# Later placement of attention, x·dt and decay steps in the "S" loop, and a pipelined gate-and-merge tail in the "O" loop

A Trainium2 kernel in raw Bass, reviewed for correctness before it was run.

## The reference

~~~python
import math
import jax, jax.numpy as jnp
from jax import lax
import numpy as np
D_MODEL = 2048
BATCH = 1
SEQ = 256
DEPTH = 1
CHUNK = 64
EPS = 1e-6
SSM_EXPAND = 2
D_INNER = SSM_EXPAND * D_MODEL
SSM_HEAD_DIM = 64
SSM_HEADS = D_INNER // SSM_HEAD_DIM
SSM_GROUPS = 8
SSM_HPG = SSM_HEADS // SSM_GROUPS
SSM_STATE = 128
SSM_CONV = 4
CONV_DIM = D_INNER + 2 * SSM_GROUPS * SSM_STATE
ATTN_HEAD_DIM = 128
ATTN_Q_HEADS = 16
ATTN_KV_HEADS = 4
ATTN_QPK = ATTN_Q_HEADS // ATTN_KV_HEADS
ATTN_SCALE = ATTN_HEAD_DIM ** -0.5
IDX_HEADS = 16
IDX_HEAD_DIM = 64
IDX_SCALE = (IDX_HEAD_DIM ** -0.5) * (IDX_HEADS ** -0.5)
TOPK_MAX = 256
Q_BLOCK = 128
N_BRANCHES = 2
D_FF = 2 * D_MODEL
FFN_CONV = 3
IN_SPLITS = (D_INNER, CONV_DIM, SSM_HEADS,
             ATTN_Q_HEADS * ATTN_HEAD_DIM, ATTN_KV_HEADS * ATTN_HEAD_DIM, ATTN_KV_HEADS * ATTN_HEAD_DIM,
             IDX_HEADS * IDX_HEAD_DIM, IDX_HEAD_DIM, IDX_HEADS,
             N_BRANCHES * D_MODEL)
D_IN_PROJ = sum(IN_SPLITS)
kernel_name = "hybrid_ssd_dsa_gated_sandwich"
def rmsnorm(x, g):
    x32 = x.astype(jnp.float32)
    y = x32 * lax.rsqrt(jnp.mean(x32 * x32, axis=-1, keepdims=True) + EPS)
    return (y * g.astype(jnp.float32)).astype(x.dtype)
def causal_dwconv(x, w, b):
    k = w.shape[0]
    length = x.shape[1]
    xp = jnp.pad(x, ((0, 0), (k - 1, 0), (0, 0)))
    y = b
    for i in range(k):
        y = y + xp[:, i:i + length] * w[i]
    return y
def split_in_proj(proj):
    offsets = [int(o) for o in np.cumsum(IN_SPLITS)[:-1]]
    return jnp.split(proj, offsets, axis=-1)
def ssd_chunked(x, dt, a, bm, cm):
    b, s = x.shape[:2]
    c = s // CHUNK
    x = x.reshape(b, c, CHUNK, SSM_GROUPS, SSM_HPG, SSM_HEAD_DIM)
    dt = dt.reshape(b, c, CHUNK, SSM_GROUPS, SSM_HPG)
    bm = bm.reshape(b, c, CHUNK, SSM_GROUPS, SSM_STATE)
    cm = cm.reshape(b, c, CHUNK, SSM_GROUPS, SSM_STATE)
    a_dt = dt * a
    xdt = x * dt[..., None]
    a_cs = jnp.cumsum(a_dt, axis=2)
    cs = jnp.moveaxis(a_cs, 2, -1)
    tri = jnp.tril(jnp.ones((CHUNK, CHUNK), dtype=bool))
    decay = jnp.exp(jnp.where(tri, cs[..., :, None] - cs[..., None, :], -jnp.inf))
    cb = jnp.einsum('bclgn,bcsgn->bcgls', cm, bm)
    y_diag = jnp.einsum('bcgls,bcgrls,bcsgrp->bclgrp', cb, decay, xdt)
    decay_to_end = jnp.exp(a_cs[:, :, -1:] - a_cs)
    states = jnp.einsum('bcsgn,bcsgr,bcsgrp->bcgrpn', bm, decay_to_end, xdt)
    chunk_decay = jnp.exp(a_cs[:, :, -1])
    def step(h, inp):
        st, dec = inp
        return h * dec[..., None, None] + st, h
    h0 = jnp.zeros((b, SSM_GROUPS, SSM_HPG, SSM_HEAD_DIM, SSM_STATE), dtype=states.dtype)
    _, h_in = lax.scan(step, h0, (jnp.moveaxis(states, 1, 0), jnp.moveaxis(chunk_decay, 1, 0)))
    h_in = jnp.moveaxis(h_in, 0, 1)
    y_off = jnp.einsum('bclgn,bcgrpn,bclgr->bclgrp', cm, h_in, jnp.exp(a_cs))
    return (y_diag + y_off).reshape(b, s, SSM_GROUPS, SSM_HPG, SSM_HEAD_DIM)
def ssd_mixer(z, xbc, dt_raw, conv_w, conv_b, dt_bias, a_log, d_skip, norm_g):
    b, s, _ = z.shape
    f32 = jnp.float32
    xbc = jax.nn.silu(causal_dwconv(xbc, conv_w, conv_b))
    xs, bm, cm = jnp.split(xbc, [D_INNER, D_INNER + SSM_GROUPS * SSM_STATE], axis=-1)
    xs = xs.reshape(b, s, SSM_GROUPS, SSM_HPG, SSM_HEAD_DIM).astype(f32)
    bm = bm.reshape(b, s, SSM_GROUPS, SSM_STATE).astype(f32)
    cm = cm.reshape(b, s, SSM_GROUPS, SSM_STATE).astype(f32)
    dt = jax.nn.softplus(dt_raw.astype(f32) + dt_bias.astype(f32)).reshape(b, s, SSM_GROUPS, SSM_HPG)
    a = -jnp.exp(a_log.astype(f32)).reshape(SSM_GROUPS, SSM_HPG)
    y = ssd_chunked(xs, dt, a, bm, cm)
    y = y + d_skip.astype(f32).reshape(SSM_GROUPS, SSM_HPG)[:, :, None] * xs
    y = y.reshape(b, s, D_INNER) * jax.nn.silu(z.astype(f32))
    yg = y.reshape(b, s, SSM_GROUPS, D_INNER // SSM_GROUPS)
    yg = yg * lax.rsqrt(jnp.mean(yg * yg, axis=-1, keepdims=True) + EPS)
    y = yg.reshape(b, s, D_INNER) * norm_g.astype(f32)
    return y.astype(z.dtype)
def dsa_mixer(q, k, v, q_idx, k_idx, w_idx):
    b, s, _ = q.shape
    f32 = jnp.float32
    top_k = min(TOPK_MAX, s // 4)
    nb = s // Q_BLOCK
    q = q.reshape(b, nb, Q_BLOCK, ATTN_KV_HEADS, ATTN_QPK, ATTN_HEAD_DIM)
    k = k.reshape(b, s, ATTN_KV_HEADS, ATTN_HEAD_DIM)
    v = v.reshape(b, s, ATTN_KV_HEADS, ATTN_HEAD_DIM)
    q_idx = q_idx.reshape(b, nb, Q_BLOCK, IDX_HEADS, IDX_HEAD_DIM)
    w_idx = w_idx.reshape(b, nb, Q_BLOCK, IDX_HEADS)
    k_idx32 = k_idx.astype(f32)
    key_pos = jnp.arange(s)
    def block(args):
        blk, qb, qib, wib = args
        qpos = blk * Q_BLOCK + jnp.arange(Q_BLOCK)
        limit = (qpos // CHUNK + 1) * CHUNK
        admissible = key_pos[None, :] < limit[:, None]
        rel = jax.nn.relu(jnp.einsum('bqhd,bkd->bqhk', qib.astype(f32), k_idx32))
        score = jnp.einsum('bqhk,bqh->bqk', rel, wib.astype(f32)) * IDX_SCALE
        score = jnp.where(admissible[None], score, -jnp.inf)
        top_val, top_idx = lax.top_k(score, top_k)
        valid = jnp.isfinite(top_val)
        kg = jax.vmap(lambda kb, ib: kb[ib])(k, top_idx)
        vg = jax.vmap(lambda vb, ib: vb[ib])(v, top_idx)
        logits = jnp.einsum('bqhgd,bqkhd->bqhgk', qb, kg).astype(f32) * ATTN_SCALE
        logits = jnp.where(valid[:, :, None, None, :], logits, -jnp.inf)
        p = jax.nn.softmax(logits, axis=-1).astype(vg.dtype)
        out = jnp.einsum('bqhgk,bqkhd->bqhgd', p, vg)
        return out.reshape(b, Q_BLOCK, ATTN_Q_HEADS * ATTN_HEAD_DIM)
    xs = (jnp.arange(nb), jnp.moveaxis(q, 1, 0), jnp.moveaxis(q_idx, 1, 0), jnp.moveaxis(w_idx, 1, 0))
    out = lax.map(block, xs)
    return jnp.moveaxis(out, 0, 1).reshape(b, s, ATTN_Q_HEADS * ATTN_HEAD_DIM)
def conv_ffn(h, w_up, conv_w, conv_b, w_down):
    u = causal_dwconv(h @ w_up, conv_w, conv_b)
    g, val = jnp.split(u, 2, axis=-1)
    return (jax.nn.gelu(g, approximate=True) * val) @ w_down
def setup_inputs(seed: int = 0) -> dict:
    key = jax.random.key(seed)
    ks = jax.random.split(key, 24)
    f32 = jnp.float32
    nrm = lambda k, shape, fan_in: jax.random.normal(k, shape, f32) * (fan_in ** -0.5)
    gain = lambda k: 1.0 + 0.02 * jax.random.normal(k, (DEPTH, D_MODEL), f32)
    dt0 = jnp.exp(jax.random.uniform(ks[9], (DEPTH, SSM_HEADS), f32) * (math.log(0.1) - math.log(0.001)) + math.log(0.001))
    dt_bias = dt0 + jnp.log(-jnp.expm1(-dt0))
    a_log = jnp.log(jax.random.uniform(ks[10], (DEPTH, SSM_HEADS), f32, 1.0, 16.0))
    return {
        "x": jax.random.normal(ks[0], (BATCH, SEQ, D_MODEL), f32),
        "norm_mix_pre": gain(ks[1]),
        "norm_mix_post": gain(ks[2]),
        "norm_ffn_pre": gain(ks[3]),
        "norm_ffn_post": gain(ks[4]),
        "w_in": nrm(ks[5], (DEPTH, D_MODEL, D_IN_PROJ), D_MODEL),
        "b_gate": 0.01 * jax.random.normal(ks[6], (DEPTH, N_BRANCHES * D_MODEL), f32),
        "conv_xbc_w": nrm(ks[7], (DEPTH, SSM_CONV, CONV_DIM), SSM_CONV),
        "conv_xbc_b": 0.01 * jax.random.normal(ks[8], (DEPTH, CONV_DIM), f32),
        "dt_bias": dt_bias,
        "a_log": a_log,
        "d_skip": 1.0 + 0.02 * jax.random.normal(ks[11], (DEPTH, SSM_HEADS), f32),
        "ssm_norm": 1.0 + 0.02 * jax.random.normal(ks[12], (DEPTH, D_INNER), f32),
        "w_ssm_out": nrm(ks[13], (DEPTH, D_INNER, D_MODEL), D_INNER),
        "w_attn_out": nrm(ks[14], (DEPTH, ATTN_Q_HEADS * ATTN_HEAD_DIM, D_MODEL), ATTN_Q_HEADS * ATTN_HEAD_DIM),
        "w_mix_out": nrm(ks[15], (DEPTH, D_MODEL, D_MODEL), D_MODEL),
        "w_up": nrm(ks[16], (DEPTH, D_MODEL, 2 * D_FF), D_MODEL),
        "conv_ffn_w": nrm(ks[17], (DEPTH, FFN_CONV, 2 * D_FF), FFN_CONV),
        "conv_ffn_b": 0.01 * jax.random.normal(ks[18], (DEPTH, 2 * D_FF), f32),
        "w_down": nrm(ks[19], (DEPTH, D_FF, D_MODEL), D_FF),
    }
def reference(x, norm_mix_pre, norm_mix_post, norm_ffn_pre, norm_ffn_post, w_in, b_gate,
              conv_xbc_w, conv_xbc_b, dt_bias, a_log, d_skip, ssm_norm, w_ssm_out, w_attn_out,
              w_mix_out, w_up, conv_ffn_w, conv_ffn_b, w_down):
    for l in range(DEPTH):
        h = rmsnorm(x, norm_mix_pre[l])
        proj = h @ w_in[l]
        z, xbc, dt_raw, q, k, v, q_idx, k_idx, w_idx, gate_logits = split_in_proj(proj)
        y_ssm = ssd_mixer(z, xbc, dt_raw, conv_xbc_w[l], conv_xbc_b[l], dt_bias[l], a_log[l],
                          d_skip[l], ssm_norm[l]) @ w_ssm_out[l]
        y_attn = dsa_mixer(q, k, v, q_idx, k_idx, w_idx) @ w_attn_out[l]
        g_ssm, g_attn = jnp.split(jax.nn.sigmoid(gate_logits + b_gate[l]), N_BRANCHES, axis=-1)
        merged = g_ssm * y_ssm + g_attn * y_attn
        x = x + rmsnorm(merged @ w_mix_out[l], norm_mix_post[l])
        h = rmsnorm(x, norm_ffn_pre[l])
        x = x + rmsnorm(conv_ffn(h, w_up[l], conv_ffn_w[l], conv_ffn_b[l], w_down[l]), norm_ffn_post[l])
    return x
_drawn_inputs = setup_inputs
def setup_inputs(seed=0):
    import zlib
    import numpy as np
    out = dict(_drawn_inputs(seed))
    spreads = {}
    factors = {'norm_mix_post': 3.354,
     'norm_ffn_pre': 3.55,
     'norm_ffn_post': 4.975,
     'b_gate': 8.0,
     'conv_xbc_b': 5.074,
     'd_skip': 5.215,
     'ssm_norm': 3.513,
     'conv_ffn_b': 7.095}
    for name, (base, spread) in spreads.items():
        noise = np.random.default_rng([zlib.crc32(name.encode()), seed]).standard_normal(out[name].shape)
        drawn = base * np.exp(spread * noise) if base else spread * noise
        out[name] = __import__('jax').numpy.asarray(drawn.astype(out[name].dtype))
    for name, factor in factors.items():
        out[name] = (out[name] * factor).astype(out[name].dtype)
    return out
~~~

## The kernel before

This version passed the check below.

Parts that the change does not touch are left out, as marked.

~~~python
from contextlib import ExitStack
import concourse.bass as bass
from concourse import mybir
F32 = mybir.dt.float32
F32R = mybir.dt.float32r
BF16 = mybir.dt.bfloat16
ALU = mybir.AluOpType
ACT = mybir.ActivationFunctionType
P = 128
T = 256
D = 2048
KT = D // P
D_INNER, D_FF = 4096, 4096
GROUPS, HPG, HEAD, STATE = 8, 8, 64, 128
HEADS = GROUPS * HPG
GX = D_INNER // GROUPS // P
QH, KVH = 16, 4
IDXH = 16
TOPK = 64
EPS = 1e-6
ATTN_SCALE = float(P) ** -0.5
IDX_SCALE = (64.0 ** -0.5) * (16.0 ** -0.5)
NONE = -1e30
TAKEN = -3e38
# ... lines 25 to 35 left out
PAR = {}
# ... lines 37 to 41 left out
PAR_ROWS = _at
PAR["skip"] = 5 * P
PAR_COLS = 5 * P + 32
HALF, TILE = {}, {}
# ... lines 46 to 51 left out
HALVES = _h
LEAD = 3
FIRST_LOADS, LOADS = 4, 2
MISC_Q = 3 + IDXH
MISC_S = 9
MISC_G = MISC_Q + GROUPS * MISC_S
MISC_M = MISC_G + GROUPS
PAR_LOADS = 14
# ... lines 60 to 73 left out
def build(nc, x, norm_mix_pre, norm_mix_post, norm_ffn_pre, norm_ffn_post, w_in, b_gate, conv_xbc_w,
# ... lines 75 to 77 left out
    with ctx:
        def sem(name):
            return ctx.enter_context(nc.semaphore(name))
        ARENA = 207 * 1024 + 512
        base = (nc.sbuf_base + 63) // 64 * 64
        ctx.enter_context(nc.sbuf_tensor("arena", [P, ARENA // 4], F32))
        K = 1024
# ... lines 85 to 91 left out
        RH, RY, RO, RG = 0, 32 * K, 96 * K, 128 * K
        RR = 160 * K
# ... lines 94 to 169 left out
        bank = [ctx.enter_context(nc.psum_tensor(f"bank{b}", [P, 512], F32)) for b in range(8)]
# ... lines 171 to 357 left out
        def _(act):
# ... lines 359 to 375 left out
            def split(i, per, c):
# ... lines 377 to 379 left out
                if not isinstance(i, int) or i * per + c >= 4:
                    act.wait_ge(half_used, i * per + (c - 3))
                act.activation(w_hi[:, c % 4, :, :], raw[:, slot, 2 * m:2 * m + 2, :], ACT.Copy).then_inc(hi_done, 1)
            def main_copy(i, halves, tiles, h, n, b):
                act.wait_ge(half_used, i * halves + (h + 1))
                if not isinstance(i, int) or i * tiles + n >= 2:
                    act.wait_ge(tile_out, i * tiles + (n - 1))
                act.activation(tmp[:, n % 2, :], bank[b][:, 0:T], ACT.Copy).then_inc(main_out, 1)
            for s in range(2):
                act.wait_ge(x_in[s], 16)
# ... lines 390 to 392 left out
            act.wait_ge(consts, 1)
            act.activation(eps[:, 4:6], eps[:, 2:4], ACT.Sqrt, scale=1.0 / D, bias=eps[:, 0:1]).then_inc(x_rms, 1)
            act.wait_ge(par_mm, 1)
            act.activation(par[:, 0:512], bank[6][:], ACT.Copy).then_inc(par_out, 1)
            act.wait_ge(par_mm, 2)
            act.activation(par[:, 512:PAR_ROWS], bank[7][:, 0:PAR_ROWS - 512], ACT.Copy).then_inc(par_out, 1)
            act.activation(par[:, 5 * P:PAR_COLS], bank[7][:, P:P + 32], ACT.Copy).then_inc(par_out, 1)
            act.wait_ge(par_out, 3)
            for h in range(LEAD):
                split(0, 0, h)
            for kt in range(KT):
                act.wait_ge(xt_mm, kt // 2 + 1)
                act.activation(h_t[:, kt, :], bank[kt // 2][:, kt % 2 * T:kt % 2 * T + T], ACT.Copy,
                               scale=col("mix_pre", kt)).then_inc(h_out, 1)
            act.wait_ge(small_in, 32)
            act.activation(small[:, 2:3], small[:, 1:2], ACT.Exp).then_inc(dt_step, 1)
            for p in range(9):
                for j in range(8):
                    h = 8 * p + j
                    split(0, 0, h + LEAD)
                    if p == 1 and j == 1:
                        act.wait_ge(dt_step, 3)
                        act.activation(dtv[:, 1, :], dtv[:, 0, :], ACT.Abs).then_inc(dt_step, 1)
                        act.wait_ge(dt_step, 4)
                        act.activation(dtv[:, 2, :], dtv[:, 1, :], ACT.Exp, scale=-1.0).then_inc(dt_step, 1)
                    if p == 1 and j == 3:
                        act.wait_ge(dt_step, 6)
# ... lines 420 to 435 left out
            H, N = HALF["S"], TILE["S"]
# ... lines 437 to 441 left out
            def attention_pt(i, a):
                act.wait_ge(misc_ready, i * MISC_S + (MISC_Q + (2, 6)[a]))
                act.activation(prob_t[:], misc[:, 0:3 * P], ACT.Copy).then_inc(misc_read, 1)
            def attention_hi(i, a):
                act.wait_ge(misc_ready, i * MISC_S + (MISC_Q + (3, 7)[a]))
                n = i * 2 + a
                dst = o_s[:, n, 0:T] if isinstance(n, int) else o_s[:, bass.ds(n, 1), 0:T].rearrange("p a t -> p (a t)")
                act.activation(dst, misc[:, 0:T], ACT.Copy).then_inc(o_hi, 1)
            def first_tap(i, k, tile):
                for t in range(2):
                    act.wait_ge(tile_out, i * 10 + (N + 2 * k + t + 1))
                    act.activation(cc[:, t, :], upad[:, t, 3:3 + T], ACT.Identity, scale=col("xbc_w", tile[t] + 3 * 48),
                                   bias=col("xbc_b", tile[t])).then_inc(tap_first, 1)
            def conv_tanh(i, k):
                for t in range(2):
                    act.wait_ge(taps, i * 6 + (2 * k + t + 1))
                    act.activation(th[:, t, :], cc[:, t, :], ACT.Tanh).then_inc(tanhs, 1)
            def z_tanh(i, k):
                for t in range(2):
                    act.wait_ge(tile_out, i * 10 + (N + 2 * k + t + 1))
                    act.activation(th[:, t, :], upad[:, t, 3:3 + T], ACT.Tanh, scale=0.5).then_inc(tanhs, 1)
            def decays(i, r):
                act.wait_ge(sums_ready, i * HPG + (r + 1))
                if r >= 2:
                    act.wait_ge(mt_done, i * HPG + (r - 1))
                act.activation(dec[:, r % 2, 0:T], sums[:, 0:T], ACT.Exp, bias=ncs_st[:, 0, r:r + 1])
                act.activation(dec[:, r % 2, T:3 * P], sums[:, T:3 * P], ACT.Exp,
                               bias=ncs_st[:, 1, r:r + 1]).then_inc(dec_done, 1)
            with act.Fori(0, GROUPS) as i:
                for j in range(40):
                    split(i, 40, H + j + LEAD)
                    if j == 2:
                        attention_exp(i, 0)
                    if j == 5:
                        attention_pt(i, 0)
                    if j == 8:
                        attention_hi(i, 0)
                        first_tap(i, 0, (i + 32, i + 40))
                    if j == 10:
                        conv_tanh(i, 0)
                    if j == 11:
                        attention_exp(i, 1)
                    if j == 13:
                        act.wait_ge(misc_ready, i * MISC_S + (MISC_Q + 5))
                        act.activation(cb[:], misc[:, 0:3 * P], ACT.Copy).then_inc(misc_read, 1)
                    if j == 15:
                        attention_pt(i, 1)
                    if j == 16:
                        first_tap(i, 1, (i * 4, i * 4 + 1))
                    if j == 18:
                        conv_tanh(i, 1)
                    if j == 19:
                        attention_hi(i, 1)
                    if j == 24:
                        first_tap(i, 2, (i * 4 + 2, i * 4 + 3))
                    if j == 26:
                        conv_tanh(i, 2)
                    if 21 <= j < 37 and j % 2 == 1:
                        decays(i, (j - 21) // 2)
                    if j == 32:
                        z_tanh(i, 3)
                    if j % 8 == 7:
                        k = j // 8
                        for t in range(2):
                            main_copy(i, 40, 10, H + j, N + 2 * k + t, (2 * k + t) % 5)
                z_tanh(i, 4)
            H, N = HALF["G"], TILE["G"]
            with act.Fori(0, GROUPS) as i:
                for j in range(16):
                    split(i, 16, H + j + LEAD)
                    if j < 4:
                        if j == 0:
                            act.wait_ge(gated, i * 4 + 4)
                        if j >= 2:
                            act.wait_ge(sq_added, i * 3 + 1)
                        act.activation(sq[:, j % 2, :], tile_of(y_raw, i * 4 + j), ACT.Square).then_inc(sq_done, 1)
                    if j == 7:
                        act.wait_ge(misc_ready, i + (MISC_G + 1))
                        act.activation(rms[:], misc[:, 0:T], ACT.Sqrt, scale=1.0 / 512,
                                       bias=eps[:, 0:1]).then_inc(misc_read, 1)
                    if 10 <= j < 14:
                        act.wait_ge(yn_done, i * 4 + (j - 9))
                        dst = y_s[:, bass.ds(i * 4 + (j - 10), 1), 0:T].rearrange("p a t -> p (a t)")
                        act.activation(dst, yn[:, j % 2, :], ACT.Copy).then_inc(yn_hi, 1)
                    if j % 8 == 7:
                        for t in range(2):
                            k = j // 8
                            main_copy(i, 16, 4, H + j, N + 2 * k + t, 2 * k + t)
            H, N = HALF["O"], TILE["O"]
            with act.Fori(0, 8) as i:
                for j in range(24):
                    split(i, 24, H + j + LEAD)
                    if j in (2, 4, 6, 8):
                        g = i * 2 + ((j - 2) // 4 * 16 + (j - 2) // 2 % 2)
                        act.activation(tile_of(gate, g), tile_of(gate, g), ACT.Tanh, scale=0.5,
                                       bias=col("gate_b", g)).then_inc(gate_tanh, 1)
                    if j in (15, 23):
                        for t in range(2):
                            n = 2 * (j // 16) + t
                            main_copy(i, 24, 4, H + j, N + n, n)
                for t in range(2):
                    act.wait_ge(yn_done, i * 2 + (33 + t))
                    dst = h_s[:, bass.ds(i * 2 + t, 1), 0:T].rearrange("p a t -> p (a t)")
                    act.activation(dst, yn[:, t, :], ACT.Copy, scale=0.5).then_inc(yn_hi, 1)
            H, N = HALF["M"], TILE["M"]
            def mix_turn(i):
                for j in range(16):
                    split(i, 16, H + j + LEAD)
                    if j % 8 == 7:
                        k = j // 8
                        for t in range(2):
                            main_copy(i, 16, 4, H + j, N + 2 * k + t, 2 * k + t)
                        for t in range(2):
                            n = 2 * k + t
                            act.wait_ge(tile_out, i * 4 + (N + n + 1))
                            act.wait_ge(sq_added, i * 4 + (24 + n - 1))
                            act.activation(sq[:, t, :], tile_of(mo, i * 4 + n), ACT.Square).then_inc(sq_done, 1)
            def x_out(g):
                for b in range(4):
                    act.wait_ge(xt2_mm, 4 * g + b + 1)
                    kt = 8 * g + 2 * b
                    act.activation(x2_t[:, kt:kt + 2, :].rearrange("p a t -> p (a t)"), bank[4 + b][:],
                                   ACT.Copy).then_inc(xt2_out, 1)
            for turns, g in (((0, 2), 0), ((2, 3), 1), ((3, 4), None)):
                with act.Fori(*turns) as i:
                    mix_turn(i)
                if g is not None:
                    x_out(g)
            def rms_of(use, scale):
                act.wait_ge(misc_ready, use + 1)
                act.activation(rms[:], misc[:, 0:T], ACT.Sqrt, scale=scale, bias=eps[:, 0:1]).then_inc(misc_read, 1)
            rms_of(MISC_M, 1.0 / D)
            for kt in range(KT):
# ... lines 575 to 578 left out
            for kt in range(KT):
                act.wait_ge(yn_done, 48 + kt + 1)
                act.activation(o_s[:, kt, 0:T], yn[:, kt % 2, :], ACT.Copy).then_inc(yn_hi, 1)
            H, N = HALF["U"], TILE["U"]
            def ffn_first(f, k):
                for t in range(2):
                    act.wait_ge(tile_out, f * 2 + (N + t + 1))
                    act.activation(fcc[:, t, :], fpad[:, k, t, 2:2 + T], ACT.Identity,
                                   scale=col("ffn_w", f + (2 * 64 + 32 * t)), bias=col("ffn_b", f + 32 * t)).then_inc(f_first, 1)
            def ffn_gelu(f):
                act.wait_ge(f_taps, f * 2 + 1)
                act.activation(fg[:], fcc[:, 0, :], ACT.Gelu_apprx_tanh).then_inc(f_gelu, 1)
            def ffn_hi(f):
                act.wait_ge(f_act, f + 1)
                dst = y_s[:, f, 0:T] if isinstance(f, int) else y_s[:, bass.ds(f, 1), 0:T].rearrange("p a t -> p (a t)")
                act.activation(dst, fa[:], ACT.Copy).then_inc(f_hi, 1)
            def ffn_turn(i, peeled):
                for k in range(2):
# ... lines 597 to 614 left out
            H, N = HALF["D"], TILE["D"]
            def down_turn(i, last):
                for k in range(2):
# ... lines 618 to 622 left out
                    for t in range(2):
                        n = 2 * k + t
                        act.wait_ge(tile_out, i * 4 + (N + n + 1))
                        act.wait_ge(sq_added, i * 4 + (56 + n - 1))
                        act.activation(sq[:, t, :], tile_of(dn, i * 4 + n), ACT.Square).then_inc(sq_done, 1)
            with act.Fori(0, 3) as i:
                down_turn(i, False)
            down_turn(3, True)
            rms_of(MISC_M + 2, 1.0 / D)
            for n in range(8):
                s, q = n % 2, n // 2
                act.wait_ge(out_mm, q + 1)
                act.activation(out_t[:, s, 512 * q:512 * q + 512], bank[4 * s + q][:], ACT.Copy).then_inc(out_copied, 1)
        @block.vector
        def _(dve):
            links = Links(dve, dve_link)
            link, linked = links.link, links.linked
            def lo(i, per, c):
                dve.wait_ge(hi_done, i * per + (c + 1))
                dve.tensor_tensor(w_lo[:, c % 4, :, :], raw[:, (c // 2) % 4, 2 * (c % 2):2 * (c % 2) + 2, :],
                                  w_hi[:, c % 4, :, :].bitcast(F32), ALU.subtract).then_inc(lo_done, 1)
            def evac(i, per, n, b, dst):
                dve.wait_ge(main_out, i * per + (n + 1))
                dve.tensor_tensor(dst, bank[b][:, T:2 * T], tmp[:, n % 2, :], ALU.add).then_inc(tile_out, 1)
            dve.wait_ge(skip_in, 16)
            dve.tensor_copy(par_rows[0:32, 5, :].rearrange("p (w c) -> p w c", w=2),
# ... lines 649 to 652 left out
            for s in range(2):
                dve.tensor_scalar(x_rows[:, s, :], x_rows[:, s, :], eps[:, 6 + s:7 + s], None,
                                  ALU.mult).then_inc(x_norm, 1)
            dve.wait_ge(par_out, 3)
            for name, n in (("xbc_w", 192), ("xbc_b", 48), ("gate_b", 32)):
                a = par[:, PAR[name]:PAR[name] + n]
                dve.tensor_scalar(a, a, 0.5, None, ALU.mult).then_inc(par_half, 1)
            for h in range(LEAD):
                lo(0, 0, h)
# ... lines 662 to 695 left out
            for p in range(9):
                for j in range(8):
# ... lines 698 to 715 left out
                    if 4 <= p < 8 and j % 2 == 1:
# ... lines 717 to 725 left out
                        dve.scalar_tensor_tensor(out=score[:, P:3 * P], in0=rel[:, c % 2, P:3 * P],
                                                 scalar=dw_tok[:, 1, 64 + c:65 + c], in1=score[:, P:3 * P],
                                                 op0=ALU.mult, op1=ALU.add).then_inc(scored, 1)
                    if p == 8 and j == 0:
                        dve.wait_ge(scored, IDXH)
# ... lines 731 to 758 left out
            H, N = HALF["S"], TILE["S"]
            def attention_logits(i, a):
# ... lines 761 to 766 left out
                dve.wait_ge(misc_read, use)
                dve.tensor_scalar(stats[:, 2:4], stats[:, 0:2], -1.0, None, ALU.mult).then_inc(lg_done, 1)
            def attention_norm(i, a):
                dve.wait_ge(exp_done, i * 2 + (a + 1))
# ... lines 771 to 773 left out
                dve.tensor_scalar(prob[:, P:3 * P], prob[:, P:3 * P], stats[:, 7:8], None,
                                  ALU.mult).then_inc(prob_done, 1)
            def attention_lo(i, a):
                n = i * 2 + a
                part = (lambda c: o_s[:, n, c:c + T]) if isinstance(n, int) else (
                    lambda c: o_s[:, bass.ds(n, 1), c:c + T].rearrange("p a t -> p (a t)"))
                dve.wait_ge(o_hi, i * 2 + (a + 1))
                dve.tensor_tensor(part(T), misc[:, 0:T], part(0).bitcast(F32), ALU.subtract).then_inc(misc_read, 1)
            def conv_taps(i, k, tile):
                mark = [0, 0]
# ... lines 784 to 796 left out
            def conv_silu(i, k, dsts):
                for t in range(2):
                    dve.wait_ge(tanhs, i * 10 + (2 * k + t + 1))
                    dve.scalar_tensor_tensor(out=dsts[t], in0=th[:, t, :], scalar=1.0, in1=cc[:, t, :],
                                             op0=ALU.add, op1=ALU.mult).then_inc(silus, 1)
            def z_silu(i, k):
                for t in range(2):
                    dve.wait_ge(tanhs, i * 10 + (2 * k + t + 1))
                    dve.scalar_tensor_tensor(out=zs[:, 2 * (k - 3) + t, :], in0=th[:, t, :], scalar=1.0,
                                             in1=upad[:, t, 3:3 + T], op0=ALU.add, op1=ALU.mult).then_inc(silus, 1)
            def gating(i, q):
                dve.wait_ge(silus, i * 10 + (7 + q))
                dve.wait_ge(y_out, i * 4 + (q + 1))
                dve.scalar_tensor_tensor(out=tile_of(y_raw, i * 4 + q), in0=yx[:, q, :], scalar=0.5, in1=zs[:, q, :],
                                         op0=ALU.mult, op1=ALU.mult).then_inc(gated, 1)
            def x_dt(i, half):
                dve.wait_ge(misc_ready, i * MISC_S + (MISC_Q + 8 + half))
                dve.wait_ge(staged_ssd, i + 1)
                dt4 = dt_st[:, :, 4 * half:4 * half + 4].rearrange("p s (r a) -> p s r a", a=1)
                dve.tensor_tensor(xdt[:, :, T * half:T * half + T].rearrange("p s (r c) -> p s r c", r=4),
                                  misc[:].rearrange("p (s r c) -> p s r c", s=2, r=4),
                                  dt4.to_broadcast([P, 2, 4, HEAD]), ALU.mult).then_inc(misc_read, 1)
            def weights_of_head(i, r):
                dve.wait_ge(dec_done, i * HPG + (r + 1))
                if r == 0:
                    dve.wait_ge(misc_read, i * MISC_S + (MISC_Q + 5))
                if r >= 2:
                    dve.wait_ge(y_mm, i * HPG + (r - 1))
                dve.tensor_tensor(mt[:, r % 2, :], dec[:, r % 2, :], cb[:], ALU.mult).then_inc(mt_done, 1)
            def y_tile(i, q):
                dve.wait_ge(y_mm, i * HPG + (2 * q + 2))
                dve.scalar_tensor_tensor(out=yx[:, q, :], in0=xc[:, q, :], scalar=col("skip", i * 4 + q),
                                         in1=y_ps[:, 0:T], op0=ALU.mult, op1=ALU.add).then_inc(y_out, 1)
            with dve.Fori(0, GROUPS) as i:
                links.enter(i, 0, 14)
                for j in range(40):
                    if j in (1, 10):
                        dve.wait_ge(misc_ready, i * MISC_S + (MISC_Q + (1 if j == 1 else 4)))
                    lo(i, 40, H + j + LEAD)
                    if j == 1:
                        attention_logits(i, 0)
                    if j == 3:
                        attention_norm(i, 0)
                    if j == 9:
                        attention_lo(i, 0)
                        conv_taps(i, 0, (i + 32, i + 40))
                    if j == 10:
                        attention_logits(i, 1)
                    if j == 11:
                        conv_silu(i, 0, (bc[:, 0, :], bc[:, 1, :]))
                    if j == 12:
                        attention_norm(i, 1)
                    if j == 17:
                        conv_taps(i, 1, (i * 4, i * 4 + 1))
                    if j == 19:
                        conv_silu(i, 1, (xc[:, 0, :], xc[:, 1, :]))
                        attention_lo(i, 1)
                    if j == 21:
                        x_dt(i, 0)
                    if j == 25:
                        conv_taps(i, 2, (i * 4 + 2, i * 4 + 3))
                    if j == 27:
                        conv_silu(i, 2, (xc[:, 2, :], xc[:, 3, :]))
                    if j == 29:
                        x_dt(i, 1)
                    if 22 <= j < 38 and j % 2 == 0:
                        weights_of_head(i, (j - 22) // 2)
                    if j in (26, 30, 34, 38):
                        y_tile(i, (j - 26) // 4)
                    if j == 33:
                        z_silu(i, 3)
                    if j in (34, 35):
                        gating(i, j - 34)
                    if j % 8 == 7:
                        k = j // 8
                        for t in range(2):
                            evac(i, 10, N + 2 * k + t, (2 * k + t) % 5, upad[:, t, 3:3 + T])
                z_silu(i, 4)
                gating(i, 2)
                gating(i, 3)
            links.leave(GROUPS)
            H, N = HALF["G"], TILE["G"]
            def scaled(dst_t, src, scale_col):
                dve.scalar_tensor_tensor(out=yn[:, dst_t, :], in0=src, scalar=scale_col, in1=rstd[:],
                                         op0=ALU.mult, op1=ALU.mult).then_inc(yn_done, 1)
            with dve.Fori(0, GROUPS) as i:
                links.enter(i, 0, 1)
                for j in range(16):
                    lo(i, 16, H + j + LEAD)
                    if j == 8:
                        dve.wait_ge(misc_read, i + (MISC_G + 1))
                        link(dve.reciprocal(rstd[:], rms[:]))
                        linked()
                    if 9 <= j < 13:
                        if j >= 11:
                            dve.wait_ge(y_split, i * 4 + (j - 10))
                        scaled((j + 1) % 2, tile_of(y_raw, i * 4 + (j - 9)), col("ssm_norm", i * 4 + (j - 9)))
                    if 10 <= j < 14:
                        dve.wait_ge(yn_hi, i * 4 + (j - 9))
                        part = lambda c: y_s[:, bass.ds(i * 4 + (j - 10), 1), c:c + T].rearrange("p a t -> p (a t)")
                        dve.tensor_tensor(part(T), yn[:, j % 2, :], part(0).bitcast(F32), ALU.subtract).then_inc(y_split, 1)
                    if j % 8 == 7:
                        for t in range(2):
                            k = j // 8
                            evac(i, 4, N + 2 * k + t, 2 * k + t, tile_of(gate, i * 4 + (2 * k + t)))
            links.leave(GROUPS)
            H, N = HALF["O"], TILE["O"]
            with dve.Fori(0, 8) as i:
                links.enter(i, 0, 4)
                for j in range(24):
                    lo(i, 24, H + j + LEAD)
                    if j in (15, 23):
                        b = j // 16
                        for t in range(2):
                            n = 2 * b + t
                            evac(i, 4, N + n, n, yn[:, t, :])
                        for t in range(2):
                            n = 2 * b + t
                            g = tile_of(gate, i * 2 + (16 * b + t))
                            dve.wait_ge(tile_out, i * 4 + (N + n + 1))
                            dve.wait_ge(gate_tanh, i * 4 + (n + 1))
                            link(dve.scalar_tensor_tensor(out=g, in0=g, scalar=1.0, in1=yn[:, t, :],
                                                          op0=ALU.add, op1=ALU.mult))
                        linked()
                for t in range(2):
                    dve.tensor_tensor(yn[:, t, :], tile_of(gate, i * 2 + t), tile_of(gate, i * 2 + (16 + t)),
                                      ALU.add).then_inc(yn_done, 1)
                for t in range(2):
                    dve.wait_ge(yn_hi, i * 2 + (33 + t))
                    part = lambda c: h_s[:, bass.ds(i * 2 + t, 1), c:c + T].rearrange("p a t -> p (a t)")
                    dve.scalar_tensor_tensor(out=part(T), in0=yn[:, t, :], scalar=0.5, in1=part(0).bitcast(F32),
                                             op0=ALU.mult, op1=ALU.subtract).then_inc(m_split, 1)
            links.leave(8)
            H, N = HALF["M"], TILE["M"]
            with dve.Fori(0, 4) as i:
                for j in range(16):
                    lo(i, 16, H + j + LEAD)
                    if j % 8 == 7:
                        for t in range(2):
                            k = j // 8
                            evac(i, 4, N + 2 * k + t, 2 * k + t, tile_of(mo, i * 4 + (2 * k + t)))
            dve.wait_ge(misc_read, MISC_M + 1)
            link(dve.reciprocal(rstd[:], rms[:]))
            linked()
            marks = []
            for kt in range(KT + 1):
                if kt < KT:
                    marks.append(link(dve.scalar_tensor_tensor(out=mo[:, kt, :], in0=mo[:, kt, :],
                                                               scalar=col("mix_post", kt), in1=rstd[:],
                                                               op0=ALU.mult, op1=ALU.mult)))
                if kt:
# ... lines 948 to 950 left out
                    dve.tensor_tensor(x2_t[:, kt - 1, :], x2_t[:, kt - 1, :], mo[:, kt - 1, :],
                                      ALU.add).then_inc(x2_done, 1)
            dve.wait_ge(misc_read, MISC_M + 2)
            link(dve.reciprocal(rstd[:], rms[:]))
            linked()
            for kt in range(KT + 1):
# ... lines 957 to 960 left out
                if kt:
                    dve.wait_ge(yn_hi, 48 + kt)
                    dve.tensor_tensor(o_s[:, kt - 1, T:2 * T], yn[:, (kt - 1) % 2, :], o_s[:, kt - 1, 0:T].bitcast(F32),
                                      ALU.subtract).then_inc(h2_split, 1)
            link(dve.memset(fpad[:, :, :, 0:2], 0.0))
            H, N = HALF["U"], TILE["U"]
# ... lines 967 to 981 left out
            def ffn_product(f):
                dve.wait_ge(f_gelu, f + 1)
                dve.wait_ge(f_taps, f * 2 + 2)
                dve.tensor_tensor(fa[:], fg[:], fcc[:, 1, :], ALU.mult).then_inc(f_act, 1)
            def ffn_lo(f):
                part = (lambda c: y_s[:, f, c:c + T]) if isinstance(f, int) else (
                    lambda c: y_s[:, bass.ds(f, 1), c:c + T].rearrange("p a t -> p (a t)"))
                dve.wait_ge(f_hi, f + 1)
                dve.tensor_tensor(part(T), fa[:], part(0).bitcast(F32), ALU.subtract).then_inc(act_split, 1)
            def ffn_turn(i, peeled):
                for k in range(2):
# ... lines 993 to 1012 left out
            H, N = HALF["D"], TILE["D"]
# ... lines 1014 to 1027 left out
            for kt in range(KT + 1):
# ... lines 1029 to 1032 left out
                if kt:
                    linked(marks[kt - 1])
                    dve.tensor_tensor(x2_t[:, kt - 1, :], x2_t[:, kt - 1, :], dn[:, kt - 1, :],
                                      ALU.add).then_inc(res_done, 1)
        @block.tensor
        def _(pe):
# ... lines 1039 to 1070 left out
            for p in range(9):
                if p >= 2:
                    pe.wait_ge(tile_out, 2 * p - 2)
                for j in range(8):
                    if p == 0:
# ... lines 1076 to 1078 left out
                    if (p, j) in ((2, 2), (3, 2)):
                        pe.wait_ge(tile_out, 2 * p)
                        if p == 3:
                            pe.wait_ge(misc_read, 2)
# ... lines 1083 to 1096 left out
                    if 4 <= p < 8 and j % 2 == 0:
                        c = 4 * (p - 4) + j // 2
                        t, r = c % 4 // 2, 64 * (c % 2)
                        pe.wait_ge(misc_read, 3 + c)
                        pe.wait_ge(tile_out, 2 * p)
                        q = q_idx[r:r + 64, (p - 1) % 2, t, :]
                        mm(misc[:, 0:P], q[:, 0:P], k_idx[r:r + 64, 0:P])
                        mm(misc[:, P:3 * P], q[:, P:T], k_idx[r:r + 64, :], False).then_inc(misc_ready, 1)
            with pe.Fori(0, 4) as i:
                for k in range(2):
                    pe.wait_ge(tile_out, i * 4 + (18 + 2 * k - 2))
                    for j in range(8):
                        half(i, 16, 72 + 8 * k + j, h_s, 2 * j, 2 * k, 2 * k + 1, j == 0)
            H, N = HALF["S"], TILE["S"]
# ... lines 1111 to 1133 left out
            def x_tok(i, half_):
# ... lines 1135 to 1140 left out
                last.then_inc(misc_ready, 1)
            def sums_of_head(i, r):
                if r == 0:
                    pe.wait_ge(staged_ssd, i + 1)
# ... lines 1145 to 1149 left out
                mm(sums[:, T:3 * P], ident_b[:], tri_b[:], False).then_inc(sums_ready, 1)
            def y_of_head(i, r):
                pe.wait_ge(mt_done, i * HPG + (r + 1))
                if r % 4 == 0:
                    pe.wait_ge(misc_read, i * MISC_S + (MISC_Q + 8 + r // 4))
                if r % 2 == 0 and r:
                    pe.wait_ge(y_out, i * 4 + r // 2)
                at = 64 * (r % 2)
                mm(y_ps[at:at + 64, 0:T], xdt[:, 0, HEAD * r:HEAD * r + HEAD], mt[:, r % 2, 0:T])
                mm(y_ps[at:at + 64, P:T], xdt[:, 1, HEAD * r:HEAD * r + HEAD], mt[:, r % 2, T:3 * P],
                   False).then_inc(y_mm, 1)
            with pe.Fori(0, GROUPS) as i:
                for k in range(5):
                    pe.wait_ge(tile_out, i * 10 + (N + 2 * k - (2 if k < 2 else 3)))
                    for m in range(8):
                        j = 8 * k + m
                        half(i, 40, H + j, h_s, 2 * m, 2 * k % 5, (2 * k + 1) % 5, m == 0)
                        if j == 0:
                            logits(i, 0)
                        if j == 4:
                            probs_t(i, 0)
                        if j == 7:
                            values(i, 0)
                        if j == 9:
                            logits(i, 1)
                        if j == 12:
                            c_b(i)
                        if j == 14:
                            probs_t(i, 1)
                        if j == 17:
                            values(i, 1)
                        if j == 20:
                            x_tok(i, 0)
                        if j == 28:
                            x_tok(i, 1)
                        if 20 <= j < 36 and j % 2 == 0:
                            sums_of_head(i, (j - 20) // 2)
                        if 23 <= j < 39 and j % 2 == 1:
                            y_of_head(i, (j - 23) // 2)
            H, N = HALF["G"], TILE["G"]
            with pe.Fori(0, GROUPS) as i:
                for k in range(2):
                    pe.wait_ge(tile_out, i * 4 + (N + 2 * k - 2))
                    for j in range(8):
                        half(i, 16, H + 8 * k + j, h_s, 2 * j, 2 * k, 2 * k + 1, j == 0)
                        if k == 0 and j == 6:
                            pe.wait_ge(sq_added, i * 3 + 3)
                            pe.wait_ge(misc_read, i + MISC_G)
                            mm(misc[:, 0:T], ones[:], sq_sum[:]).then_inc(misc_ready, 1)
            H, N = HALF["O"], TILE["O"]
            pe.wait_ge(y_split, 32)
            with pe.Fori(0, 8) as i:
                pe.wait_ge(tile_out, i * 4 + (N - 2))
                for j in range(16):
                    half(i, 24, H + j, y_s, 2 * j, 0, 1, j == 0)
                pe.wait_ge(tile_out, i * 4 + N)
                for j in range(8):
                    half(i, 24, H + 16 + j, o_s, 2 * j, 2, 3, j == 0)
            H, N = HALF["M"], TILE["M"]
            pe.wait_ge(m_split, KT)
            def mix_turn(i):
                for k in range(2):
                    pe.wait_ge(tile_out, i * 4 + (N + 2 * k - 2))
                    for j in range(8):
                        half(i, 16, H + 8 * k + j, h_s, 2 * j, 2 * k, 2 * k + 1, j == 0)
# ... lines 1215 to 1238 left out
            H, N = HALF["U"], TILE["U"]
            with pe.Fori(0, 16) as i:
                for k in range(2):
                    pe.wait_ge(tile_out, i * 4 + (N + 2 * k - 2))
                    for j in range(8):
                        pe.wait_ge(h2_split, 2 * j + 2)
                        half(i, 16, H + 8 * k + j, o_s, 2 * j, 2 * k, 2 * k + 1, j == 0)
            H, N = HALF["D"], TILE["D"]
            with pe.Fori(0, 4) as i:
                for k in range(2):
                    pe.wait_ge(tile_out, i * 4 + (N + 2 * k - 2))
                    for j in range(16):
                        pe.wait_ge(act_split, 2 * j + 2)
# ... lines 1252 to 1262 left out
_INS = ["x", "norm_mix_pre", "norm_mix_post", "norm_ffn_pre", "norm_ffn_post", "w_in", "b_gate", "conv_xbc_w",
        "conv_xbc_b", "dt_bias", "a_log", "d_skip", "ssm_norm", "w_ssm_out", "w_attn_out", "w_mix_out", "w_up",
        "conv_ffn_w", "conv_ffn_b", "w_down"]
def kernel(**inputs):
# ... lines 1267 to 1271 left out
    for name in _INS:
        a = np.ascontiguousarray(inputs[name])
        arrays[f"in_{name}"] = a
        args.append(nc.dram_tensor(f"in_{name}", a.shape, mybir.dt.from_np(a.dtype), kind="ExternalInput").ap())
    args.append(nc.dram_tensor("out", (1, T, D), F32, kind="ExternalOutput").ap())
# ... lines 1277 to 1280 left out
~~~

## The change

In the "S" loop, the steps passed between PE, ACT and DVE are moved one or two half-tiles later, so each consumer arrives when its producer has finished and not before. In the "O" loop, gating of the second branch, the merge and the high/low split of one trip are carried into the early half-tiles of the next trip, where they overlap with that trip's matmuls. ACT and DVE peel trip 0, run trips 1 to 7 with `before = i - 1`, and finish trip 7 after the loop. The arithmetic and the total count on every semaphore are meant to stay the same.

~~~diff
--- before.py
+++ after.py
@@ -471,21 +471,22 @@
                 for j in range(40):
                     split(i, 40, H + j + LEAD)
                     if j == 2:
                         attention_exp(i, 0)
-                    if j == 5:
+                    if j == 6:
                         attention_pt(i, 0)
+                    if j == 9:
+                        attention_hi(i, 0)
                     if j == 8:
-                        attention_hi(i, 0)
                         first_tap(i, 0, (i + 32, i + 40))
                     if j == 10:
                         conv_tanh(i, 0)
-                    if j == 11:
+                    if j == 13:
                         attention_exp(i, 1)
-                    if j == 13:
+                    if j == 14:
                         act.wait_ge(misc_ready, i * MISC_S + (MISC_Q + 5))
                         act.activation(cb[:], misc[:, 0:3 * P], ACT.Copy).then_inc(misc_read, 1)
-                    if j == 15:
+                    if j == 16:
                         attention_pt(i, 1)
                     if j == 16:
                         first_tap(i, 1, (i * 4, i * 4 + 1))
                     if j == 18:
@@ -495,10 +496,10 @@
                     if j == 24:
                         first_tap(i, 2, (i * 4 + 2, i * 4 + 3))
                     if j == 26:
                         conv_tanh(i, 2)
-                    if 21 <= j < 37 and j % 2 == 1:
-                        decays(i, (j - 21) // 2)
+                    if 22 <= j < 38 and j % 2 == 0:
+                        decays(i, (j - 22) // 2)
                     if j == 32:
                         z_tanh(i, 3)
                     if j % 8 == 7:
                         k = j // 8
@@ -527,23 +528,31 @@
                         for t in range(2):
                             k = j // 8
                             main_copy(i, 16, 4, H + j, N + 2 * k + t, 2 * k + t)
             H, N = HALF["O"], TILE["O"]
-            with act.Fori(0, 8) as i:
+            def merged_hi(i):
+                for t in range(2):
+                    act.wait_ge(yn_done, i * 2 + (33 + t))
+                    dst = h_s[:, 2 * i + t, 0:T] if isinstance(i, int) else (
+                        h_s[:, bass.ds(i * 2 + t, 1), 0:T].rearrange("p a t -> p (a t)"))
+                    act.activation(dst, yn[:, t, :], ACT.Copy, scale=0.5).then_inc(yn_hi, 1)
+            def branch_turn(i, before):
                 for j in range(24):
                     split(i, 24, H + j + LEAD)
+                    if before is not None and j == 3:
+                        merged_hi(before)
                     if j in (2, 4, 6, 8):
                         g = i * 2 + ((j - 2) // 4 * 16 + (j - 2) // 2 % 2)
                         act.activation(tile_of(gate, g), tile_of(gate, g), ACT.Tanh, scale=0.5,
                                        bias=col("gate_b", g)).then_inc(gate_tanh, 1)
                     if j in (15, 23):
                         for t in range(2):
                             n = 2 * (j // 16) + t
                             main_copy(i, 24, 4, H + j, N + n, n)
-                for t in range(2):
-                    act.wait_ge(yn_done, i * 2 + (33 + t))
-                    dst = h_s[:, bass.ds(i * 2 + t, 1), 0:T].rearrange("p a t -> p (a t)")
-                    act.activation(dst, yn[:, t, :], ACT.Copy, scale=0.5).then_inc(yn_hi, 1)
+            branch_turn(0, None)
+            with act.Fori(1, 8) as i:
+                branch_turn(i, i - 1)
+            merged_hi(7)
             H, N = HALF["M"], TILE["M"]
             def mix_turn(i):
                 for j in range(16):
                     split(i, 16, H + j + LEAD)
@@ -829,41 +838,43 @@
                                          in1=y_ps[:, 0:T], op0=ALU.mult, op1=ALU.add).then_inc(y_out, 1)
             with dve.Fori(0, GROUPS) as i:
                 links.enter(i, 0, 14)
                 for j in range(40):
-                    if j in (1, 10):
+                    if j in (1, 12):
                         dve.wait_ge(misc_ready, i * MISC_S + (MISC_Q + (1 if j == 1 else 4)))
                     lo(i, 40, H + j + LEAD)
                     if j == 1:
                         attention_logits(i, 0)
                     if j == 3:
                         attention_norm(i, 0)
+                    if j == 10:
+                        attention_lo(i, 0)
                     if j == 9:
-                        attention_lo(i, 0)
                         conv_taps(i, 0, (i + 32, i + 40))
-                    if j == 10:
+                    if j == 12:
                         attention_logits(i, 1)
                     if j == 11:
                         conv_silu(i, 0, (bc[:, 0, :], bc[:, 1, :]))
-                    if j == 12:
+                    if j == 14:
                         attention_norm(i, 1)
                     if j == 17:
                         conv_taps(i, 1, (i * 4, i * 4 + 1))
                     if j == 19:
                         conv_silu(i, 1, (xc[:, 0, :], xc[:, 1, :]))
+                    if j == 20:
                         attention_lo(i, 1)
-                    if j == 21:
+                    if j == 22:
                         x_dt(i, 0)
                     if j == 25:
                         conv_taps(i, 2, (i * 4 + 2, i * 4 + 3))
                     if j == 27:
                         conv_silu(i, 2, (xc[:, 2, :], xc[:, 3, :]))
-                    if j == 29:
+                    if j == 30:
                         x_dt(i, 1)
-                    if 22 <= j < 38 and j % 2 == 0:
-                        weights_of_head(i, (j - 22) // 2)
-                    if j in (26, 30, 34, 38):
-                        y_tile(i, (j - 26) // 4)
+                    if 23 <= j < 39 and j % 2 == 1:
+                        weights_of_head(i, (j - 23) // 2)
+                    if j in (27, 31, 35, 39):
+                        y_tile(i, (j - 27) // 4)
                     if j == 33:
                         z_silu(i, 3)
                     if j in (34, 35):
                         gating(i, j - 34)
@@ -900,34 +911,55 @@
                             k = j // 8
                             evac(i, 4, N + 2 * k + t, 2 * k + t, tile_of(gate, i * 4 + (2 * k + t)))
             links.leave(GROUPS)
             H, N = HALF["O"], TILE["O"]
-            with dve.Fori(0, 8) as i:
-                links.enter(i, 0, 4)
+            def gated_branch(i, b):
+                for t in range(2):
+                    n = 2 * b + t
+                    g = tile_of(gate, i * 2 + (16 * b + t))
+                    dve.wait_ge(tile_out, i * 4 + (N + n + 1))
+                    dve.wait_ge(gate_tanh, i * 4 + (n + 1))
+                    link(dve.scalar_tensor_tensor(out=g, in0=g, scalar=1.0, in1=yn[:, t, :], op0=ALU.add, op1=ALU.mult))
+            def merge(i):
+                linked()
+                for t in range(2):
+                    dve.tensor_tensor(yn[:, t, :], tile_of(gate, i * 2 + t), tile_of(gate, i * 2 + (16 + t)),
+                                      ALU.add).then_inc(yn_done, 1)
+            def merged_lo(i):
+                for t in range(2):
+                    dve.wait_ge(yn_hi, i * 2 + (33 + t))
+                    part = (lambda c: h_s[:, 2 * i + t, c:c + T]) if isinstance(i, int) else (
+                        lambda c: h_s[:, bass.ds(i * 2 + t, 1), c:c + T].rearrange("p a t -> p (a t)"))
+                    dve.scalar_tensor_tensor(out=part(T), in0=yn[:, t, :], scalar=0.5, in1=part(0).bitcast(F32),
+                                             op0=ALU.mult, op1=ALU.subtract).then_inc(m_split, 1)
+            def branch_turn(i, before):
                 for j in range(24):
                     lo(i, 24, H + j + LEAD)
+                    if before is not None:
+                        if j == 1:
+                            gated_branch(before, 1)
+                        if j == 2:
+                            merge(before)
+                        if j == 4:
+                            merged_lo(before)
                     if j in (15, 23):
                         b = j // 16
                         for t in range(2):
-                            n = 2 * b + t
-                            evac(i, 4, N + n, n, yn[:, t, :])
-                        for t in range(2):
-                            n = 2 * b + t
-                            g = tile_of(gate, i * 2 + (16 * b + t))
-                            dve.wait_ge(tile_out, i * 4 + (N + n + 1))
-                            dve.wait_ge(gate_tanh, i * 4 + (n + 1))
-                            link(dve.scalar_tensor_tensor(out=g, in0=g, scalar=1.0, in1=yn[:, t, :],
-                                                          op0=ALU.add, op1=ALU.mult))
-                        linked()
-                for t in range(2):
-                    dve.tensor_tensor(yn[:, t, :], tile_of(gate, i * 2 + t), tile_of(gate, i * 2 + (16 + t)),
-                                      ALU.add).then_inc(yn_done, 1)
-                for t in range(2):
-                    dve.wait_ge(yn_hi, i * 2 + (33 + t))
-                    part = lambda c: h_s[:, bass.ds(i * 2 + t, 1), c:c + T].rearrange("p a t -> p (a t)")
-                    dve.scalar_tensor_tensor(out=part(T), in0=yn[:, t, :], scalar=0.5, in1=part(0).bitcast(F32),
-                                             op0=ALU.mult, op1=ALU.subtract).then_inc(m_split, 1)
-            links.leave(8)
+                            if j == 15 and before is not None:
+                                dve.wait_ge(m_split, before * 2 + (t + 1))
+                            if j == 23:
+                                linked()
+                            evac(i, 4, N + 2 * b + t, 2 * b + t, yn[:, t, :])
+                        if b == 0:
+                            gated_branch(i, 0)
+            branch_turn(0, None)
+            with dve.Fori(1, 8) as i:
+                links.enter(i, 1, 4)
+                branch_turn(i, i - 1)
+            links.leave(7)
+            gated_branch(7, 1)
+            merge(7)
+            merged_lo(7)
             H, N = HALF["M"], TILE["M"]
             with dve.Fori(0, 4) as i:
                 for j in range(16):
                     lo(i, 16, H + j + LEAD)
@@ -1165,28 +1197,28 @@
                         j = 8 * k + m
                         half(i, 40, H + j, h_s, 2 * m, 2 * k % 5, (2 * k + 1) % 5, m == 0)
                         if j == 0:
                             logits(i, 0)
-                        if j == 4:
+                        if j == 5:
                             probs_t(i, 0)
-                        if j == 7:
+                        if j == 8:
                             values(i, 0)
-                        if j == 9:
+                        if j == 11:
                             logits(i, 1)
-                        if j == 12:
+                        if j == 13:
                             c_b(i)
-                        if j == 14:
+                        if j == 15:
                             probs_t(i, 1)
-                        if j == 17:
+                        if j == 18:
                             values(i, 1)
-                        if j == 20:
+                        if j == 21:
                             x_tok(i, 0)
-                        if j == 28:
+                        if j == 29:
                             x_tok(i, 1)
-                        if 20 <= j < 36 and j % 2 == 0:
-                            sums_of_head(i, (j - 20) // 2)
-                        if 23 <= j < 39 and j % 2 == 1:
-                            y_of_head(i, (j - 23) // 2)
+                        if 21 <= j < 37 and j % 2 == 1:
+                            sums_of_head(i, (j - 21) // 2)
+                        if 24 <= j < 40 and j % 2 == 0:
+                            y_of_head(i, (j - 24) // 2)
             H, N = HALF["G"], TILE["G"]
             with pe.Fori(0, GROUPS) as i:
                 for k in range(2):
                     pe.wait_ge(tile_out, i * 4 + (N + 2 * k - 2))
~~~

## The check

The check is the build for the chip, then a run in the instruction-level simulator with its race detector on. The run must end, and the outputs must be finite and agree with the reference within bounds. The ways it can end:

A. it passes
B. a data race: two accesses to the same memory (SBUF, PSUM or DRAM) that nothing orders, a PSUM bank conflict among them
C. a semaphore race: a wait that different increments can meet, or an increment or clear that is not ordered with a wait and can change what the wait sees
D. deadlock or hang: instructions wait on each other for ever, whether the build finds the cycle, the simulator stops, or the run times out
E. NaN or inf turns up in an output or on the way
F. wrong values: finite, but they differ from the reference by more than the check allows
G. a read of memory that was never written or still holds another tile's data, or an access out of bounds
H. the build refuses the kernel: no space, an operand or instruction that the hardware rules do not allow, or a check of the builder such as low-precision accumulation
I. the chip stops the program with an error

## The review, before the run

**misc bank, "S" loop.** PE's order is unchanged: logits 0 (j=0), probs 0 (5), values 0 (8), logits 1 (11), c_b (13), probs 1 (15), values 1 (18), x_tok (21, 29). These are uses +1 to +9, equal to `MISC_S`.
- Readers follow in the same order: DVE 1, ACT 6, ACT/DVE 9/10, DVE 12, ACT 14, ACT 16, ACT/DVE 19/20, DVE 22, DVE 30.
- The hoisted wait `if j in (1, 12)` moved together with `attention_logits(i, 1)`.
- Increments of `misc_read` from the two engines stay serialised by the chain.

**Deadlock, "S" loop.** `split` at j needs PE halves through H+j-1. `lo` at j needs that split. PE's half at j needs `lo` from DVE step j-3.
- logits 1 at PE 11 needs `attention_lo` at DVE 10, which needs `attention_hi` at ACT 9, which needs values at PE 8.
- probs 1 at PE 15 needs norm at DVE 14, exp at ACT 13 and logits at DVE 12.
- Heads: sums at PE 21+2r, `decays` at ACT 22+2r, `weights_of_head` at DVE 23+2r, `y_of_head` at PE 24+2r.
- `y_tile(q)` at DVE 27+4q needs `y_of_head(2q+1)` at PE 26+4q, and precedes `y_of_head(2q+2)` at PE 28+4q.
- The last head is at PE 38 and the last `y_tile` at DVE 39, both inside the 40 steps. No cycle found.

**Reused buffers, "S" loop.**
- `cc`: `first_tap(i, 0)` now precedes `attention_hi`, but it still waits on `tile_out` from an evac that follows the last `conv_silu`.
- `xc`: `conv_silu(i, 1)` at 19 is still before `attention_lo(i, 1)` at 20.
- `dec` and `mt` keep their `mt_done` and `y_mm` waits. `xdt` is rewritten only after `y_tile(3)` has seen all eight `y_mm`.

**`yn`, "O" loop.** This is the most exposed buffer, because it holds branch 0, then branch 1, then the merged value.
- Evac of branch 1 at j=23 follows `linked()`, so `gated_branch(i, 0)` has finished reading.
- `merge(before)` begins with `linked()`, covering branch 1's reads of `yn` and both `gate` results.
- `merged_hi` waits for `yn_done` 33+2i+t; `merged_lo` waits for `yn_hi` 33+2i+t. The "G" loop left both at 32, and both end at 48, as the later `48 + kt + 1` needs.
- Evac at j=15 waits `dve.wait_ge(m_split, before * 2 + (t + 1))`, which follows both the ACT and the DVE reads.
- Total `m_split` is 16, matching `pe.wait_ge(m_split, KT)`.

**`gate`.** ACT's tanh works on trip i's tiles while DVE works on those of `before`; the tiles are distinct. `gate_tanh` before*4+(n+1) matches the order 2i, 2i+1, 2i+16, 2i+17.

**`h_s`.** It is written later than before, and the "O" matmuls read only `y_s` and `o_s`.

**Deadlock, "O" loop.** ACT's `merged_hi` at j=3 needs DVE's merge at j=2, which needs only splits through j=2. DVE's `merged_lo` at j=4 needs ACT j=3. `tile_out` order and PE's waits are unchanged.

**Link counts.** Peeled trip 2, seven trips of 4, tail 2: 32, as 8×4 was before. `links.enter(i, 1, 4)` and `links.leave(7)` fit a first index and a trip count. The class is not shown; if `leave` took an end index, later waits would be four short and `merge(7)` would race.

**Build.** `Fori` with a nonzero start and functions taking an int or a loop value already exist (`x_out` turns, `down_turn(3, True)`). `i - 1` is a plain affine expression. `H, N` are rebound only after the trip-7 tail. Shapes, dtypes and numerics are unchanged.

**Least trust:** the link bookkeeping around the peeled "O" loop, then the unseen staging code in case it blocks a load queue on a step that moved.

A 82%, B 6%, C 2%, D 5%, E 0.5%, F 1.5%, G 0.5%, H 2%, I 0.5%

Forecast: A.

## The result

The version passed the check.

## Which parts matter

Each of these was run through the same check:

- the change without its part at lines 542 to 833 (from `for t in range(2):`) of the kernel before: deadlocked ("DeadlockException: Deadlock detected! / simulate(): machine quiescent with 14 timeline(s) still parked — deadlock: /   core 0 I-2104: parked on SemWait { wait: SyncWait { sync_type: semaphore, id: 106, ant_name: Some("half_used"), wait_mode: sem_ge_reg, wait_value: None, wait_reg: Some("Activation_tmp_2101") }, receive_overhead_ns: 8 }")
- the change without its part at lines 904 to 1188 (from `with dve.Fori(0, 8) as i:`) of the kernel before: passed the check

## Why

The full change passed, so the questions are what keeps it clear of deadlock and how much the two partial runs prove.

**The ring behind both loops.**
- ACT's `split` at step j waits for `half_used` H+j, so PE must have finished its halves through j-1.
- DVE's `lo` at step j waits for that split.
- PE's half at step j needs the `lo` of DVE step j-3.

After its half j, PE can therefore wait on ACT or DVE work up to step j+1. ACT after `split` j can wait on DVE work up to step j. DVE after `lo` j can wait on ACT work up to step j+4. They are counted from the printed waits of `split` and `lo`; the body of `half` is left out and is taken to wait for the `lo` of its own half-tile. They leave aside `main_copy` and `evac`, which need the PE half of their own step.

**misc in the "S" loop.** The order of uses is unchanged. `values(i, 0)` at PE 8 is followed by `attention_hi` at ACT 9 and `attention_lo` at DVE 10. `logits(i, 1)` is at PE 11, and DVE's wait for it is `if j in (1, 12):`. That wait had to move with the rest.

The first partial run restores `(1, 10)`. The wait then stands before `lo` and `attention_lo(i, 0)` in DVE step 10. It asks for the fourth use of `misc`, while `attention_lo` still has to read the third. If `logits` waits for that read (its lines are left out), PE stops after half 11. ACT then passes `split` at j=12, which needs H+12, and parks at j=13 on `half_used`. The reported park on `half_used` with a register value agrees with this.

**The same run removes something else.** It also drops ACT's `branch_turn(0, None)`, the `Fori(1, 8)` and `merged_hi(7)`. `branch_turn` stays defined but is never called, so ACT emits no splits for the "O" loop. That would also end with ACT parked on `half_used`, in the "M" loop. By code order the "S" loop comes first, but the message does not say which loop stopped. The run proves that the part belongs with the rest; it does not isolate the moved wait.

**The merge in the "O" loop.** ACT's `merged_hi(before)` at j=3 waits for `yn_done` from `merge(before)` at DVE 2, within the bound of 3. Placed at DVE 4, `merge` would sit behind `lo` 4. That needs ACT's `split` 4, which follows the waiting `merged_hi`, so the two would block each other (not run).

**The second partial run.** It keeps DVE's old "O" loop and PE's old "S" steps beside the new ACT code and DVE's new "S" steps, and it passes. DVE's old tail, after step 23, waits for `yn_hi`, which ACT now gives at step 3 of the next trip: 27 = 23+4, exactly at the bound. PE's old `logits(i, 1)` at 9, if it waits for the read of the third use, waits for DVE 10, again exactly at the bound. So these moves are not needed to pass this check; they may serve speed (not measured).

**Data in `yn` and `gate`.**
- `merge` begins with `linked()`, which covers the in-place gate results and the reads of `yn`.
- The evacuation of branch 1 at j=23 comes after `linked()`.
- The evacuation at j=15 waits for `m_split`, which comes after `merged_lo` and so after `yn_hi`.

DVE's old loop has no such `m_split` wait. Its waits on `yn_hi` order ACT's reads, and it passed, so that loop does not show whether the new wait is required.

**Counts.** `yn_done` runs from 32 to 48. `m_split` gives 16. Links total 2 + 7·4 + 2 = 32, as 8·4 did.

**Not settled.** The `Links` class is left out. The pass agrees with `links.enter(i, 1, 4)` and `links.leave(7)` but does not show their arithmetic.

## On a chip

Nothing above ran on a chip. The Trainium skill's page on the Vector engine says that, with no semaphore between two consecutive instructions, a same-engine read after write was measured to return stale data. On a chip `merge` should therefore rest on `linked()` waiting for the right count, and that count rests on left-out code and the simulator pass.

## The review in hindsight

The forecast was right. The step that decided it was ordering every handoff by half-tile step, together with the note that "The hoisted wait `if j in (1, 12)` moved together with `attention_logits(i, 1)`". The first partial run, which puts that wait back to 10 among other things, deadlocked. The step "ACT's `merged_hi` at j=3 needs DVE's merge at j=2, which needs only splits through j=2" also holds by count.

The doubt about `links.leave(7)` was reasonable, since the class is left out, and the pass agrees with reading the argument as a trip count. The review listed orders without working out how many steps of room each wait has. Those bounds would have shown that the "O" merge may sit no later than DVE step 3 while `merged_hi` is at ACT step 3. This is a gap in depth and not an error.

## What to carry to other kernels

When steps that engines hand to each other in a pipelined loop are moved, work out from the ring of buffers how many steps ahead each engine may wait on another, and compare every moved wait with that bound. Move a wait that stands ahead of its consumer together with that consumer, and check what else the waiting engine still has to release behind it. A partial run that also removes a call proves only that the pieces belong together; read what it really leaves in the program before naming a cause.
